# Two-layer hybrid step: retention, window, differential and HGRN mixers plus FFN

A Trainium2 kernel in Tile, and a series of changes to it. Each change is traced through the code, then its result is given.

The kernel runs two layers over 640 tokens, 128 of context and 512 of latent, with 1024 features laid out on partitions. Dense products split weights and activations into two F32R parts and add three matmuls per 128-row block in PSUM. The mixers are Python generators that `Weave` steps in the letter order of `SCHEDULE`, while its slot counts check that shared buffers are free. Loads go through the sync queue. The Scalar and Vector engines evacuate PSUM, and with GpSimd they normalise and form the high and low parts. Tile derives the semaphores from tile accesses, and `run` adds NoSync edges that only fix the issue order of Tensor engine instructions.

## The inputs

The reference program's inputs, by name, type and shape:

~~~text
x_prompt: float32 [1, 128, 1024]
x_sample: float32 [1, 512, 1024]
state_ret: float32 [1, 2, 2, 4, 64, 64]
cache_win_k: float32 [1, 2, 2, 128, 64]
cache_win_v: float32 [1, 2, 2, 128, 64]
cache_diff_k: float32 [1, 2, 4, 2, 128, 32]
cache_diff_v: float32 [1, 2, 4, 128, 64]
state_hgrn: float32 [1, 2, 2, 4, 64, 64]
c: float32 [1, 1024]
c_ctx: float32 [1024]
norm1_g: float32 [2, 1024]
norm2_g: float32 [2, 1024]
w_ada: float32 [2, 1024, 6144]
b_ada: float32 [2, 6144]
w_in: float32 [2, 1024, 3584]
ret_decay: float32 [2, 2, 4]
ret_norm_g: float32 [2, 256]
win_q_norm: float32 [2, 64]
win_k_norm: float32 [2, 64]
win_sink: float32 [2, 4]
diff_q_norm: float32 [2, 32]
diff_k_norm: float32 [2, 32]
diff_lambda: float32 [2, 4, 32]
diff_norm_g: float32 [2, 256]
hgrn_lb_logits: float32 [2, 2, 256]
hgrn_norm_g: float32 [2, 256]
w_out: float32 [2, 1024, 1024]
w_ffn_in: float32 [2, 1024, 5632]
w_ffn_out: float32 [2, 2816, 1024]
~~~

## The kernel

This version passes the check below. Parts that the changes do not touch are left out, as marked.

~~~python
import math
from contextlib import ExitStack, contextmanager
import numpy as np
import concourse.bass as bass
import concourse.tile as tile
from concourse import mybir
from concourse._compat import with_exitstack
F32 = mybir.dt.float32
F32R = mybir.dt.float32r
U8 = mybir.dt.uint8
AF = mybir.ActivationFunctionType
ALU = mybir.AluOpType
AX = mybir.AxisListType
P = 128
DM = 1024
KT = DM // P
DEPTH = 2
CTX = 128
LAT = 512
TOK = CTX + LAT
HALF = TOK // 2
HD = 64
NH = 4
FFN = 2816
GROUPS = (8, 8, 4, 2)
EPS = 1e-6
LATE = 300
MIXERS = dict(H0="0A", H1="1B", R0="2C", R1="3D", D0="4E", D1="5F", W="6G")
SCHEDULE = ('0a0a0a0a0aAaA2aA2aA2aA2aACaACaAC3aAC3aAC3aAC3aACDaACDaACDaCDaCDaCDaCaCDaACDaACDaADaADaAD1aD1aD1aD1aD1aBaB4aB4aB4aBEaBE5aBE5aBE5aBEFaBEFaBEFaBEFaBEFaBEFaBEFaBEF6BEF6BE6BE6ABCDEFGoEFGoEFGoEFGoEFoEFoEFEFEFEFEFEFEFEFEFEFEFEFEFEFEFGoEFGoFGFGFGFGFGFGoghoghoghoghghghghghghghghghghghghgh', '0a0a0a0a0aAaA2aA2aA2aA2aACaACaAC3aAC3aAC3aAC3aACDaACDaACDaCDaCDaCDaCaCDaACDaACDaADaADaAD1aD1aD1aD1aD1BB4B4B4BEBE5BE5BE5BEFBEFBEFBEFBEFBEFBEFBEF6BEF6BE6BE6ABCDEFGoEFGoEFGoEFGoEFoEFoEFEFEFEFEFEFEFEFEFEFEFEFEFEFEFGoEFGoFGFGFGFGFGFGoghoghoghoghghghghghghghghghghghghgh')
LN_LO = 2.0 ** -50
LEVELS = (1, 2, 4, 8, 16, 32, 64)
DELTA_W = LAT + 384
KEYS = TOK + P
RET0, WIN0, DIF0, HGR0 = 0, 2, 4, 6
FT = FFN // P
OUT_ORDER = (6, 7, 0, 1, 4, 5, 2, 3)
OUT_K = (HGR0, HGR0 + 1, RET0, RET0 + 1, DIF0, DIF0 + 1, WIN0, WIN0 + 1)
TABLE = {AF.Exp: "natural_log_exp_and_others", AF.Ln: "natural_log_exp_and_others",
         AF.Silu: "silu_and_others", AF.Sigmoid: "sigmoid_and_others"}
HID_TAGS = (("h_qg", 1), ("h_kk", 1), ("h_PR", 1), ("h_XY", 1), ("land", 2), ("land", 2), ("st", 4), ("st", 4))
SLOTS = dict(h_qg=1, h_PR=1, h_kk=1, h_XY=1, h_at=1, vraw=1, vtok=3, h_QK=2, O=1, land=2, st=4, kst=2, tz=2, vc=3,
             hT=0, n_sq=2, mH=0, mR=0, g1=0, mD=0, x0=1, x1=1, x2=1, x3=1, x4=1, x5=1, x6=1, x7=1)
IN_TILES = dict(H0=(18, 20, 22, 24, 26), H1=(19, 21, 23, 25, 27), R0=(0, 2, 4, 6), R1=(1, 3, 5, 7),
                D0=(12, 14, 16), D1=(13, 15, 17), W=(10, 11, 8, 9))
def in_order(l):
    left = {letters[0]: list(IN_TILES[m]) for m, letters in MIXERS.items()}
    return [left[c].pop(0) for c in SCHEDULE[l] if c in left]
class Weave:
    def __init__(self, slots):
        self.slots = dict(slots)
        self.chains = {}
    def start(self, name, gen):
        self.chains[name] = [gen, None]
    def take(self, need):
        for t, n in need.items():
            self.slots[t] -= n
            assert self.slots[t] >= 0, t
    def give(self, **held):
        for t, n in held.items():
            self.slots[t] += n
    def step(self, name):
        g = self.chains[name]
        self.take(g[1] or {})
        try:
            g[1] = next(g[0])
        except StopIteration:
            del self.chains[name]
    def run(self, schedule, jobs):
        for name in schedule:
            if name in jobs:
                need, fn = jobs[name].pop(0)
                self.take(need)
                fn()
            else:
                self.step(name)
        assert not self.chains and not any(jobs.values()), (self.chains, jobs)
@with_exitstack
def hybrid_step(ctx: ExitStack, tc: tile.TileContext, i, o):
    nc = tc.nc
    PSUM = bass.MemoryType.PSUM
    cst = ctx.enter_context(tc.tile_pool(name="cst", bufs=1))
    lay = ctx.enter_context(tc.tile_pool(name="lay", bufs=1))
    big = ctx.enter_context(tc.tile_pool(name="big", bufs=1))
    wp = ctx.enter_context(tc.tile_pool(name="wp", bufs=3))
    dr = ctx.enter_context(tc.tile_pool(name="dr", bufs=1, space=bass.MemoryType.DRAM))
    wk = ctx.enter_context(tc.tile_pool(name="wk", bufs=1))
    psp = ctx.enter_context(tc.tile_pool(name="psp", bufs=1, space=PSUM))
    V, S, G, T, DMA = nc.vector, nc.scalar, nc.gpsimd, nc.tensor, nc.sync
    weave = Weave(SLOTS)
    run_ = {"on": False, "last": None}
    def in_run(fn):
        if not run_["on"]:
            return fn()
        if run_["last"] is None:
            run_["last"] = fn()
            return run_["last"]
        with tc.high_priority():
            e = fn()
        no_sync(e, run_["last"])
        run_["last"] = e
        return e
    @contextmanager
    def run():
        if run_["on"]:
            yield
            return
        run_.update(on=True, last=None)
        yield
        run_.update(on=False, last=None)
    def no_sync(inst, other, reason="issue order"):
        tc.add_manual_dep(inst.ins, other.ins.name,
                          mybir.DependencyInfo(mybir.DependencyClass.NoSync, mybir.DependencyReason.DATA),
                          reason=reason)
    def mm(out, lhsT, rhs, start=True, stop=True):
        return in_run(lambda: T.matmul(out, lhsT=lhsT, rhs=rhs, start=start, stop=stop))
    def tp(out, in_, idn):
        return in_run(lambda: T.transpose(out, in_, idn))
    def load_const(name, shape, dt=F32):
        t = cst.tile(shape, dt, name=name)
        DMA.dma_start(out=t, in_=i[name])
        return t
    def ps_acc():
        return psp.tile([P, 512], F32, tag="acc", name="acc", bufs=2)
    def ps_s():
        return psp.tile([P, 2, 512], F32, tag="S", name="S", bufs=2)
    def ps_t():
        return psp.tile([P, 512], F32, tag="T", name="T", bufs=1)
    def ps_o():
        return psp.tile([P, 512], F32, tag="O", name="O", bufs=1)
    def pair(tag, bufs, dt=F32):
        return wk.tile([P, 2, TOK], dt, tag=tag, name=tag, bufs=bufs)
    def landing():
        t = wk.tile([P, TOK + KEYS], F32, tag="land", name="land", bufs=2)
        return t[:, 0:TOK], t[:, TOK:]
    def one(tag, bufs, cols=TOK, dt=F32):
        return wk.tile([P, cols], dt, tag=tag, name=tag, bufs=bufs)
    def t512(cols=LAT):
        return one("t512", 3, cols)
    def spare():
        return big.tile([P, 2, TOK], F32, tag="hT", name="hT", bufs=8)
    def small(cols, tag, bufs=4):
        return wk.tile([P, cols], F32, tag=tag, name=tag, bufs=bufs)
    table = {"kind": None, "seen": [], "open": None}
    def act(out, in_, func, **kw):
        kind = TABLE[func]
        if table["kind"] != kind:
            p = S.preload_act_table_set(kind)
            for e in table["seen"]:
                no_sync(p, e)
            table.update(kind=kind, seen=[], open=p)
        e = S.activation(out, in_, func, **kw)
        no_sync(e, table["open"])
        table["seen"].append(e)
    def r32(ap):
        return ap.bitcast(F32)
    cT = cst.tile([P, KT, 32], F32, name="cT")
    G.memset(cT, 0.0)
    craw = cst.tile([P, KT, 2], F32, name="craw")
    DMA.dma_start(out=craw, in_=i["cond"])
    act(cT[:, :, 0:2], craw, AF.Silu)
    def x_tile(k):
        return big.tile([P, TOK], F32, tag=f"x{k}", name=f"x{k}", bufs=1)
    def load_x(l, k):
        t = x_tile(k)
        DMA.dma_start(out=t, in_=i["xT"][k] if l == 0 else xs[k])
        return t
    xs = [dr.tile([P, TOK], F32, tag=f"xs{k}", name=f"xs{k}") for k in range(KT)]
# ... lines 168 to 170 left out
    eps = cst.tile([P, 1], F32, name="eps")
# ... lines 172 to 174 left out
    AHEAD = 2
# ... lines 176 to 194 left out
    def raw_tile():
        return wp.tile([P, KT, P], F32, tag="raw", name="raw", bufs=2)
    def load_w(src, nk):
        raw = raw_tile()
        w = wp.tile([P, 2, KT, P], F32R, tag="w", name="w", bufs=3)
        DMA.dma_start(out=raw[:, 0:nk], in_=src)
        S.copy(w[:, 0, 0:nk], raw[:, 0:nk])
        V.tensor_tensor(out=w[:, 1, 0:nk], in0=raw[:, 0:nk], in1=r32(w[:, 0, 0:nk]), op=ALU.subtract)
        return w
    state = {"used": 0}
    def prefetch(n):
        while len(loaded) < min(len(queue), n):
            loaded.append(load_w(*queue[len(loaded)]))
    def next_w():
        j = state["used"]
        state["used"] += 1
        prefetch(j + 1 + AHEAD)
        w, loaded[j] = loaded[j], None
        return w, queue[j][1]
    def dense_half(w, k0, xs_, evac, hf, ps):
        nk = len(xs_)
        sl = slice(hf * HALF, (hf + 1) * HALF)
        for k in range(nk):
            with run():
                mm(ps, w[:, 0, k0 + k], xs_[k][:, 0, sl], start=(k == 0), stop=False)
                mm(ps, w[:, 0, k0 + k], xs_[k][:, 1, sl], start=False, stop=False)
                mm(ps, w[:, 1, k0 + k], xs_[k][:, 0, sl], start=False, stop=(k == nk - 1))
        evac(hf, sl, ps)
    def dense(xs_, evac, wide=False):
        w, nk = next_w()
        big_ps = ps_s() if wide else None
        for hf in range(2):
            dense_half(w, 0, xs_[:nk], evac, hf, (big_ps[:, hf] if wide else ps_acc())[:, 0:HALF])
    def dense_by_half(xs_, evac, norm, x=None):
        ws = [next_w()[0] for _ in range(2)]
        for hf in range(2):
            for n in range(KT):
                dense_half(ws[n // 4], 2 * (n % 4), xs_, evac(n), hf, ps_acc()[:, 0:HALF])
                if norm:
                    norm.add(n, hf, x)
            if norm:
                norm.root(hf)
        if norm:
            norm.hs.extend(new_h())
            for hf in range(2):
                norm.scale(hf, x)
                norm.shift(hf)
    biases = [None]
    def ada(l, r, mod, room, keep):
        box = {}
        def products(ps, raw, k, start, stop):
            view = raw.rearrange("p b (j q) -> p b j q", q=32)
            with run():
                for j in range(4):
                    mm(ps[32 * j:32 * j + 32, 0:256], cT[:, k, :], view[:, :, j, :], start=start, stop=stop)
        def load(k):
            box[k] = room()
            DMA.dma_start(out=box[k], in_=i["w_ada"][l, r, k])
        def step(k):
            if k == 0 and not keep:
                load(0)
            if keep:
                load(k)
            elif k + 1 < KT:
                load(k + 1)
            raw = box.pop(k)
            if k == 0 and r == 1:
                biases[0] = load_lay(l, "b_ada", [P, 6, KT])
            if k == 0:
                box["sum"] = wk.tile([P, 256], F32, tag="ada", name="ada", bufs=1)
                box["ps"] = ps_o() if keep else None
            sb = box["sum"]
            if keep:
                products(box["ps"], raw, k, k == 0, k == KT - 1)
                if k == KT - 1:
                    S.copy(sb, box["ps"][:, 0:256])
            else:
                ps = ps_t()
                products(ps, raw, k, True, True)
                if k == 0:
                    S.copy(sb, ps[:, 0:256])
                else:
                    V.tensor_tensor(out=sb, in0=sb, in1=ps[:, 0:256], op=ALU.add)
            if k == KT - 1:
                if r == 2:
                    weave.give(g1=1)
                tr = t512()[:, 0:256]
                V.transpose(out=tr, in_=sb)
                V.tensor_tensor(out=mod[:, r], in0=tr.rearrange("p (b c) -> p b c", c=32)[:, :, 0:2],
                                in1=biases[0][:, r, :, None].to_broadcast([P, KT, 2]), op=ALU.add)
        return [lambda k=k: step(k) for k in range(KT)]
    def mod_scale(mod, r, g):
        sc = lay.tile([P, KT, 2], F32, tag=f"sc{r}", name=f"sc{r}", bufs=1)
        V.tensor_scalar(out=sc, in0=mod[:, r], scalar1=-1.0, scalar2=-1.0, op0=ALU.mult, op1=ALU.add)
        V.tensor_tensor(out=sc, in0=sc, in1=g[:, :, None].to_broadcast([P, KT, 2]), op=ALU.mult)
        return sc
    def block_norm(src, blk, spread, n, apply):
        yield dict(n_sq=1)
        sq = one("n_sq", 2)
        S.activation(sq, src, AF.Square)
        rows = [slice(64 * u, 64 * u + 64) for u in range(2)]
        sums = ps_t()[:, 0:HALF]
        with run():
            for u in range(2):
                mm(sums[rows[u]], blk, sq[:, u * HALF:(u + 1) * HALF])
        y, t = sq[:, 0:HALF], sq[:, HALF:TOK]
        rstd(sums, y, t, n)
        yield
        ps = ps_s()[:, :, 0:HALF]
        with run():
            for u in range(2):
                mm(ps[:, u], spread[rows[u]], y[rows[u]])
        apply(ps)
        weave.give(n_sq=1)
    def in_halves(t):
        return t.rearrange("p (u t) -> p u t", u=2)
    def rstd(ps, y, t, n):
        act(y, ps, AF.Ln, scale=1.0 / n, bias=eps)
        act(y, y, AF.Exp, scale=-0.5)
        S.activation(t, y, AF.Square, scale=math.sqrt(0.5 / n))
        V.scalar_tensor_tensor(out=t, in0=ps, scalar=EPS * n, in1=t, op0=ALU.add, op1=ALU.mult)
        V.scalar_tensor_tensor(out=y, in0=t, scalar=-1.5, in1=y, op0=ALU.add, op1=ALU.mult)
    def new_h():
        return [big.tile([P, 2, TOK], F32R, tag="hT", name="hT", bufs=8) for _ in range(KT)]
    class Norm:
        CUTS = ((0, 0, CTX), (1, CTX, HALF)), ((1, HALF, TOK),)
        def __init__(self, sc, mod, r_sh, hs):
            self.sc, self.mod, self.r_sh, self.hs = sc, mod, r_sh, hs
            self.sums = [None, None]
            self.count = [0, 0]
            self.y = [None, None]
        def add(self, k, hf, x):
            sl = slice(hf * HALF, (hf + 1) * HALF)
            if self.count[hf] == 0:
                self.sums[hf] = one(("n_sq", "vtok")[hf], (2, 3)[hf]).rearrange("p (u t) -> p u t", u=2)
            j = self.count[hf]
            self.count[hf] += 1
            a = self.sums[hf][:, j % 2]
            sq = t512()[:, 0:HALF] if j > 1 else a
            S.activation(sq, x[k][:, sl], AF.Square)
            if j > 1:
                (V, G)[j % 2].tensor_tensor(out=a, in0=a, in1=sq, op=ALU.add)
        def root(self, hf):
            ps = ps_t()[:, 0:HALF]
            for j in range(2):
                mm(ps, ones, self.sums[hf][:, j], start=(j == 0), stop=(j == 1))
            if hf == 0:
                self.ys = one("n_sq", 2)
            self.y[hf] = self.ys[:, hf * HALF:(hf + 1) * HALF]
            rstd(ps, self.y[hf], self.sums[hf][:, 0], DM)
        def scale(self, hf, x):
            if hf == 0:
                self.ts = [pair("h_QK", 2) for _ in range(2)] + [pair("h_at", 1), pair("h_XY", 1)]
            for k in range(KT):
                for c, a, b in self.CUTS[hf]:
                    V.scalar_tensor_tensor(out=self.ts[k // 2][:, k % 2, a:b], in0=x[k][:, a:b],
                                           scalar=self.sc[:, k, c:c + 1],
                                           in1=self.y[hf][:, a - hf * HALF:b - hf * HALF],
                                           op0=ALU.mult, op1=ALU.mult)
        def shift(self, hf):
            for k in range(KT):
                h, t = self.hs[k], self.ts[k // 2][:, k % 2]
                for c, a, b in self.CUTS[hf]:
                    sh = self.mod[:, self.r_sh, k, c:c + 1]
                    S.activation(h[:, 0, a:b], t[:, a:b], AF.Identity, bias=sh)
                    V.scalar_tensor_tensor(out=h[:, 1, a:b], in0=t[:, a:b], scalar=sh, in1=r32(h[:, 0, a:b]),
                                           op0=ALU.add, op1=ALU.subtract)
    def qk_norm(raw, gain, blk, n):
        return block_norm(raw, *blk, n, lambda y: V.scalar_tensor_tensor(
            out=in_halves(raw), in0=in_halves(raw), scalar=gain, in1=y, op0=ALU.mult, op1=ALU.mult))
    def finish_mix(ob, gain, gate):
        def apply(y):
            V.scalar_tensor_tensor(out=in_halves(ob), in0=in_halves(ob), scalar=gain, in1=y, op0=ALU.mult, op1=ALU.mult)
            if gate is not None:
                V.tensor_tensor(out=ob, in0=ob, in1=gate, op=ALU.mult)
        return block_norm(ob, *blk64, HD, apply)
    def split_mix(ob):
        m = big.tile([P, 2, TOK], F32R, tag="hT", name="hT", bufs=8)
        S.copy(m[:, 0], ob)
        V.tensor_tensor(out=m[:, 1], in0=ob, in1=r32(m[:, 0]), op=ALU.subtract)
        return m
    def to_tok(src):
        dst = wk.tile([P, 5, P], F32, tag="vtok", name="vtok", bufs=3)
        for c0, c1 in ((0, 4), (4, 5)):
            ps = ps_t()
            with run():
                for c in range(c0, c1):
                    tp(ps[:, (c - c0) * P:(c - c0 + 1) * P], src[:, c * P:(c + 1) * P], ident)
            S.copy(dst[:, c0:c1], ps[:, 0:(c1 - c0) * P].rearrange("p (c f) -> p c f", f=P))
        return dst
    def apply_rope(lat, ti):
        half = 16 >> (ti // 2)
        sw = t512()
        V.stream_shuffle(sw, lat, mask=[p ^ half for p in range(32)])
        V.tensor_tensor(out=lat, in0=lat, in1=rope[:, ti], op=ALU.mult)
        V.tensor_tensor(out=sw, in0=sw, in1=rope[:, ti + 1], op=ALU.mult)
        V.tensor_tensor(out=lat, in0=lat, in1=sw, op=ALU.add)
    def parts(src, tag, bufs, cols):
        t = wk.tile([P, 2, cols], F32R, tag=tag, name=tag, bufs=bufs)
        S.copy(t[:, 0], src)
        G.tensor_tensor(out=t[:, 1], in0=src, in1=r32(t[:, 0]), op=ALU.subtract)
        return t
    def q_parts(src):
        return parts(src, "st", 4, TOK)
    def k_parts(src):
        return parts(src, "kst", 2, src.shape[1])
    def scores(ps, cols, K, kc, Q, qc, rows):
        with run():
            for n, (kp, qp) in enumerate(((0, 0), (0, 1), (1, 0))):
                for r, p in reversed(list(zip(rows, ps))):
                    mm(p[:, cols], K[r, kp, kc], Q[r, qp, qc], start=(n == 0), stop=(n == 2))
    def copy_to(dst):
        return lambda hf, sl, ps: S.copy(dst[:, sl], ps)
    def silu_gate(g):
        t = one("n_sq", 2)
        act(t, g, AF.Sigmoid)
        G.tensor_tensor(out=g, in0=g, in1=t, op=ALU.mult)
    def hgrn(l, hp, lb, gain, ms):
        qg, PR = pair("h_qg", 1), pair("h_PR", 1)
        vraw = one("vraw", 1)
        q, gate = qg[:, 0], qg[:, 1]
        jobs = [lambda j=j, d=d: in_tile(copy_to(d))
                for j, d in enumerate((q, PR[:, 0], PR[:, 1], vraw, gate))]
        return jobs, lambda: hgrn_chain(l, hp, qg, PR, vraw, lb, gain, ms)
    H_LAND = dict(h_qg=1, h_PR=1, vraw=1)
    def hgrn_chain(l, hp, qg, PR, vraw, lb, gain, ms):
# ... lines 421 to 426 left out
        XY = pair("h_XY", 1)
# ... lines 428 to 466 left out
        for li, h in enumerate(LEVELS):
            yield dict(h_QK=1)
            def sp(t):
                return t.rearrange("p (n u h) -> p n u h", u=2, h=h)
            qk = pair("h_QK", 2)
            Q, K = qk[:, 0], qk[:, 1]
# ... lines 473 to 507 left out
        KE = pair("h_QK", 2)
        act(KE, XY, AF.Exp)
        V.tensor_tensor(out=KE, in0=KE, in1=kk, op=ALU.mult)
        QE = pair("h_QK", 2)
# ... lines 512 to 515 left out
        for d in range(2):
            yield dict(O=1)
            s0 = wk.tile([P, HD], F32, tag=f"h_s{d}", name=f"h_s{d}", bufs=4)
# ... lines 519 to 521 left out
            for n_, c in enumerate((0,) + order[:3]):
                ps = ps_t()
                tp(ps[:, 0:P], KE[:, d, c * P:(c + 1) * P], ident)
                kt_ = wk.tile([P, P], F32, tag="ktok", name="ktok", bufs=2)
# ... lines 526 to 529 left out
                sn = wk.tile([P, HD], F32, tag=tg, name=tg, bufs=bf)
# ... lines 531 to 567 left out
    def retention(l, rp, ra, gain, ms):
        (q, k), gate, vraw = landing(), x_tile(R_GATE[rp]), one("vraw", 1)
        k = k[:, 0:TOK]
        jobs = [lambda: in_tile(copy_to(q)),
                lambda: in_tile(lambda hf, sl, ps: S.mul(k[:, sl], ps, HD ** -0.5)),
                lambda: in_tile(copy_to(vraw)),
                lambda: in_tile(copy_to(gate))]
        return jobs, lambda: ret_chain(l, rp, q, k, gate, vraw, ra, gain, ms)
    R_GATE = (DIF0 + 1, HGR0 + 1)
    def ret_chain(l, rp, q, k, gate, vraw, ra, gain, ms):
# ... lines 578 to 587 left out
        K, Q = k_parts(k), q_parts(q)
# ... lines 589 to 592 left out
        for d in range(2):
            kg = wk.tile([P, P], F32, tag="ktok", name="ktok", bufs=2)
# ... lines 595 to 601 left out
        so = wk.tile([P, 2, HD], F32, tag="r_so", name="r_so", bufs=1)
# ... lines 603 to 607 left out
        s0 = wk.tile([P, 2, HD], F32, tag="r_s0", name="r_s0", bufs=1)
# ... lines 609 to 667 left out
    def diff(l, dp, dg, neglam, gain, ms):
        (q, k), vraw = landing(), one("vraw", 1)
        jobs = [lambda: in_tile(copy_to(q)), lambda: in_tile(copy_to(k)), lambda: in_tile(copy_to(vraw))]
        return jobs, lambda: diff_chain(l, dp, q, k, vraw, dg, neglam, gain, ms)
    D_LAND = dict(land=1, vraw=1)
    def diff_chain(l, dp, q, k, vraw, dg, neglam, gain, ms):
# ... lines 674 to 678 left out
        vc = wk.tile([P, P], F32, tag="vc", name="vc", bufs=3)
        DMA.dma_start(out=vc, in_=i["c_dv"][l, dp])
        yield from qk_norm(k[:, 0:TOK], dg[:, 1:2], blk32, 32)
        DMA.dma_start(out=o["dk"][l, dp], in_=k[:, 0:CTX])
        apply_rope(k[:, CTX:TOK], 2)
        yield
        yield from qk_norm(q, dg[:, 0:1], blk32, 32)
        apply_rope(q[:, CTX:TOK], 2)
        yield dict(st=1, kst=1)
        K, Q = k_parts(k), q_parts(q)
        weave.give(land=1)
        scale = 32 ** -0.5
        held = {"st": 1, "kst": 1, f"x{DIF0 + dp}": 1}
        more = {} if dp else {"tz": 2, f"x{WIN0}": 1, f"x{WIN0 + 1}": 1}
        held.update(more)
        yield {f"x{DIF0 + dp}": 1, **more}
        ob = x_tile(DIF0 + dp)
        def soft(qt, a):
            nk = 1 if qt == 0 else 5
            if dp:
                pp = spare()
                pp = [pp[:, m] for m in range(2)]
            elif a:
                pp = [one("tz", 2, TOK) for m in range(2)]
            else:
                pp = [x_tile(WIN0 + m) for m in range(2)]
            ss = small(2, "d_ss")
            W = nk * P
            hw = P if qt == 0 else HALF
            nh = 1 if qt == 0 else 2
            pss = [ps_s() for _ in range(2)]
            rows = [slice(32 * (2 * a + m), 32 * (2 * a + m) + 32) for m in range(2)]
            with run():
                for hf in range(nh):
                    c0 = 0 if qt == 0 else CTX + hf * HALF
                    scores([ps[:, hf] for ps in pss], slice(0, hw), Q, slice(qt * P, (qt + 1) * P),
                           K, slice(c0, c0 + hw), rows)
            for m in range(2):
                ps = pss[m]
                m1, nb = small(1, "d_m1"), small(1, "d_nb")
                V.tensor_reduce(out=m1, in_=ps[:, 0:nh, 0:hw], axis=AX.XY, op=ALU.max)
                V.tensor_scalar(out=nb, in0=m1, scalar1=-scale, scalar2=None, op0=ALU.mult)
                act(pp[m][:, 0:W].rearrange("p (u t) -> p u t", u=nh), ps[:, 0:nh, 0:hw], AF.Exp, scale=scale, bias=nb, accum_out=ss[:, m:m + 1])
            rr = small(2, "d_rr")
            V.reciprocal(rr, ss)
            V.tensor_scalar(out=rr[:, 1:2], in0=rr[:, 1:2], scalar1=neglam, scalar2=None, op0=ALU.mult)
            p0, p1 = pp[0][:, 0:W], pp[1][:, 0:W]
            S.mul(p1, p1, rr[:, 1:2])
            V.scalar_tensor_tensor(out=p0, in0=p0, scalar=rr[:, 0:1], in1=p1, op0=ALU.mult, op1=ALU.add)
            return pp
        def turn(qt, a, soft_):
            nk = 1 if qt == 0 else 5
            p0, pt = soft_
            for k0, k1 in (((0, 1),) if qt == 0 else ((0, 4), (4, 5))):
                ps = ps_t()
                with run():
                    for k in range(k0, k1):
                        tp(ps[:, (k - k0) * P:(k - k0 + 1) * P], p0[:, k * P:(k + 1) * P], ident)
                S.copy(pt[:, k0 * P:k1 * P], ps[:, 0:(k1 - k0) * P])
            return pt
        def pv(qt, pts):
            nk = 1 if qt == 0 else 5
            po = ps_o()
            with run():
                for k in reversed(range(nk)):
                    for a in (1, 0):
                        r = slice(64 * a, 64 * a + 64)
                        v = vtok[:, 0, r] if qt == 0 else vtok[:, 1 + k, r] if k < 4 else vc[:, r]
                        mm(po[r, 0:P], v, pts[a][:, k * P:(k + 1) * P], start=(k == nk - 1), stop=(k == 0))
            S.copy(ob[:, qt * P:(qt + 1) * P], po[:, 0:P])
# ... lines 749 to 766 left out
        weave.give(mD=1)
    def window(l, wg, sink, ms):
        kv, qq = landing(), landing()
        dst = (kv[1], kv[0], qq[0], qq[1])
        jobs = [lambda d=d: in_tile(copy_to(d)) for d in dst]
        return jobs, lambda: win_chain(l, *dst, wg, sink, ms)
    W_LAND = dict(land=2)
    def win_chain(l, k, v, q0, q1, wg, sink, ms):
# ... lines 775 to 777 left out
        vc = wk.tile([P, P], F32, tag="vc", name="vc", bufs=3)
# ... lines 779 to 784 left out
        K = k_parts(k)
# ... lines 786 to 794 left out
        yield {f"x{WIN0}": 1, f"x{WIN0 + 1}": 1}
        heads = [slice(64 * g, 64 * g + 64) for g in range(2)]
        plan = ((((0, P, 0),), (None, None), ("t0",)),
                (((P, 2 * P, 0), (TOK, P, 2 * P)), (None, 1), ("t1", "t2", "c")),
# ... lines 799 to 802 left out
        def soft(t, qt):
            keys, mk, vals = plan[qt]
            W = len(vals) * P
            ps = ps_s()
            with run():
                for k0, n, d0 in keys:
                    scores([ps[:, g] for g in range(2)], slice(d0, d0 + n), Qs[t], slice(qt * P, (qt + 1) * P),
                           K, slice(k0, k0 + n), heads)
            for e in range(2):
                if mk[e] is not None:
                    blk = ps[:, :, mk[e] * P:(mk[e] + 1) * P]
                    V.tensor_tensor(out=blk, in0=blk, in1=wmask[:, e:e + 1].to_broadcast([P, 2, P]), op=ALU.add)
            m = small(2, "w_m")
            V.tensor_reduce(out=m, in_=ps[:, :, 0:W], axis=AX.X, op=ALU.max)
            nb, es, ss = small(2, "w_nb"), small(2, "w_es"), small(2, "w_ss")
            hh = slice(2 * t, 2 * t + 2)
            V.scalar_tensor_tensor(out=nb, in0=m, scalar=-HD ** -0.5, in1=sink[:, 1, hh], op0=ALU.mult, op1=ALU.min)
            V.tensor_tensor(out=es, in0=nb, in1=sink[:, 0, hh], op=ALU.add)
            pp = spare()
            for u in range(2):
                act(pp[:, u, 0:W], ps[:, u, 0:W], AF.Exp, scale=HD ** -0.5, bias=nb[:, u:u + 1],
                             accum_out=ss[:, u:u + 1])
            act(es, es, AF.Exp)
            V.tensor_tensor(out=ss, in0=ss, in1=es, op=ALU.add)
            V.reciprocal(ss, ss)
            for u in range(2):
                V.tensor_scalar(out=pp[:, u, 0:W], in0=pp[:, u, 0:W], scalar1=ss[:, u:u + 1], scalar2=None,
                                op0=ALU.mult)
            return pp
        def turn(qt, pp):
            n = len(plan[qt][2])
            pts = []
            for u in range(2):
                ps = ps_t()
                with run():
                    for k in range(n):
                        tp(ps[:, k * P:(k + 1) * P], pp[:, u, k * P:(k + 1) * P], ident)
                pt = pp[:, u, 0:n * P]
                S.copy(pt, ps[:, 0:n * P])
                pts.append(pt)
            return pts
        def pv(t, qt, pts):
            vals = plan[qt][2]
            po = ps_o()
            n = len(vals)
            with run():
                for k in range(n):
                    for g in (1, 0):
                        v = vc[:, heads[g]] if vals[k] == "c" else vtok[:, int(vals[k][1]), heads[g]]
                        mm(po[heads[g], 0:P], v, pts[g][:, k * P:(k + 1) * P], start=(k == 0), stop=(k == n - 1))
            S.copy(obs[t][:, qt * P:(qt + 1) * P], po[:, 0:P])
        left = [2]
        def group(g):
# ... lines 856 to 869 left out
    def load_lay(l, name, shape):
        t = lay.tile(shape, F32, tag=name, name=name, bufs=1)
        DMA.dma_start(out=t, in_=i[name][l])
        return t
    def bcast(l, name, shape):
        t = lay.tile(shape, F32, tag=name, name=name, bufs=1)
        DMA.dma_start(out=t, in_=i[name][l].partition_broadcast(P))
        return t
    def new_mod():
        return lay.tile([P, 6, KT, 2], F32, tag="mod", name="mod", bufs=2)
    mod = new_mod()
    def layer_scalars(l):
# ... lines 882 to 887 left out
        for nm, src, shp in (("dd", rdd, [P, 2, 2]), ("hp", rdh, [P, 2, NH])):
            t = lay.tile(shp, F32, tag="ra_" + nm, name="ra_" + nm, bufs=1)
            act(t, src, AF.Exp)
            ra[nm] = t
        for nm, ends in (("sc", (-1.0, 1.0)), ("bi", (0.0, -(LAT + 1.0)))):
            t = lay.tile([P, 2, 2], F32, tag="ra_" + nm, name="ra_" + nm, bufs=1)
# ... lines 894 to 896 left out
        hn = lay.tile([P, 2, NH], F32, tag="ra_hn", name="ra_hn", bufs=1)
        V.tensor_scalar(out=hn, in0=ra["hp"], scalar1=-1.0, scalar2=None, op0=ALU.mult)
        ra["hn"] = hn
        gt = lay.tile([P, 2, NH], F32, tag="ra_g", name="ra_g", bufs=1)
# ... lines 901 to 904 left out
        sk = lay.tile([P, 2, NH], F32, tag="sink2", name="sink2", bufs=1)
# ... lines 906 to 909 left out
        dlp = lay.tile([P, 2, 32], F32, tag="dlp", name="dlp", bufs=1)
        dlv = dl.rearrange("p (a b) d -> p a b d", b=2)
        V.tensor_tensor(out=dlp, in0=dlv[:, :, 0], in1=dlv[:, :, 1], op=ALU.mult)
        dls = lay.tile([P, 4], F32, tag="dls", name="dls", bufs=1)
        V.tensor_reduce(out=dls[:, 0:2], in_=dlp, axis=AX.X, op=ALU.add)
        act(dls[:, 0:2], dls[:, 0:2], AF.Exp)
        V.tensor_tensor(out=dls[:, 2:3], in0=dls[:, 1:2], in1=dls[:, 0:1], op=ALU.subtract)
        V.tensor_scalar(out=dls[:, 3:4], in0=dls[:, 2:3], scalar1=-lam_init, scalar2=None, op0=ALU.add)
        neglam = dls[:, 3:4]
        dgn = lay.tile([P, 2], F32, tag="dgn", name="dgn", bufs=1)
# ... lines 920 to 924 left out
    for hf in range(2):
        for k in range(KT):
            norm.add(k, hf, x)
        norm.root(hf)
    def room(tag, bufs):
        return lambda: pair(tag, bufs).rearrange("p u t -> p (u t)")[:, 0:DM].rearrange("p (b t) -> p b t", t=P)
    for f in ada(0, 1, mod, room("st", 4), True):
        f()
    norm.sc = mod_scale(mod, 1, load_lay(0, "norm1", [P, KT]))
    hs = norm.hs = new_h()
    for hf in range(2):
        norm.scale(hf, x)
    prefetch(2)
    for f in ada(0, 0, mod, room("st", 4), True):
        f()
    for hf in range(2):
        norm.shift(hf)
    blk64 = load_const("blk64", [P, 64]), load_const("spr64", [P, P])
    blk32 = load_const("blk32", [P, 64]), load_const("spr32", [P, P])
    rope = load_const("rope", [P, 4, LAT])
    wmask = load_const("wmask", [P, 2, P])
    lmask = cst.tile([P, len(LEVELS), P], U8, name="lmask")
    lmf = pair("h_QK", 2).rearrange("p u t -> p (u t)")[:, 0:len(LEVELS) * P].rearrange("p (l t) -> p l t", t=P)
    DMA.dma_start(out=lmf, in_=i["lmask"])
    G.tensor_copy(lmask, lmf)
    pcol = load_const("pcol", [P, 2])
    lbl = cst.tile([P, DEPTH, 4], F32, name="lbl")
    DMA.dma_start(out=lbl, in_=i["hgrn_lb"])
    lmx = cst.tile([P, 4], F32, name="lmx")
    V.tensor_tensor(out=lmx, in0=lbl[:, 0], in1=lbl[:, 1], op=ALU.max)
    V.tensor_tensor(out=lbl, in0=lbl, in1=lmx[:, None, :].to_broadcast([P, DEPTH, 4]), op=ALU.subtract)
    act(lbl, lbl, AF.Exp)
    V.tensor_tensor(out=lmx, in0=lbl[:, 0], in1=lbl[:, 1], op=ALU.add)
    V.reciprocal(lmx, lmx)
    V.tensor_tensor(out=lbl, in0=lbl, in1=lmx[:, None, :].to_broadcast([P, DEPTH, 4]), op=ALU.mult)
    lba = cst.tile([P, DEPTH, 4, 2], F32, name="lba")
    V.tensor_tensor(out=lba[:, 0, :, 0], in0=lbl[:, 0], in1=lbl[:, 0], op=ALU.subtract)
    V.tensor_tensor(out=lmx, in0=lbl[:, 0], in1=lbl[:, 1], op=ALU.add)
    V.tensor_tensor(out=lba[:, 1, :, 0], in0=lmx, in1=lbl[:, 1], op=ALU.subtract)
    V.tensor_scalar(out=lba[:, :, :, 1], in0=lba[:, :, :, 0], scalar1=-1.0, scalar2=1.0, op0=ALU.mult, op1=ALU.add)
    small_l = layer_scalars(0)
    for l in range(DEPTH):
# ... lines 967 to 969 left out
        mixers = dict(
# ... lines 971 to 976 left out
            W=(W_LAND, lambda: window(l, qkg[:, 0:2], sk, ms)))
# ... lines 978 to 980 left out
        for m, (job_name, chain) in MIXERS.items():
            land, build = mixers[m]
            box = []
            def job(j, build=build, box=box, chain=chain, last=len(IN_TILES[m]) - 1):
                if j == 0:
                    box.extend(build())
                left[0] -= 1
                box[0][j]()
                if j == last:
                    weave.start(chain, box[1]())
                if not left[0]:
                    weave.give(hT=8)
# ... lines 993 to 999 left out
        def residual(n, r, to=None):
            def ev(hf, sl, ps):
                for c, (a, b) in enumerate(((0, CTX), (CTX, TOK))):
                    a2, b2 = max(a, sl.start), min(b, sl.stop)
                    if a2 < b2:
                        V.scalar_tensor_tensor(out=(to or x)[n][:, a2:b2], in0=ps[:, a2 - sl.start:b2 - sl.start],
                                               scalar=mod[:, r, n, c:c + 1], in1=x[n][:, a2:b2],
                                               op0=ALU.mult, op1=ALU.add)
            return ev
# ... lines 1009 to 1054 left out
        for gi, gn in enumerate(GROUPS):
            if gi < 3:
                hid = []
            for j in range(gn):
# ... lines 1059 to 1061 left out
                def ev(hf, sl, ps):
                    V.tensor_tensor(out=sg[:, sl], in0=sg[:, sl], in1=ps, op=ALU.mult)
                    S.copy(ht[:, 0, sl], sg[:, sl])
                    V.tensor_tensor(out=ht[:, 1, sl], in0=sg[:, sl], in1=r32(ht[:, 0, sl]), op=ALU.subtract)
                dense(h2, ev, wide=(gi == 0 and j == 0))
                hid.append(ht)
            if gi < 2:
# ... lines 1069 to 1072 left out
        if l + 1 < DEPTH:
            small_l = layer_scalars(l + 1)
            sc1 = mod_scale(mod_n, 1, load_lay(l + 1, "norm1", [P, KT]))
            hs = []
        dense_by_half(hid[4:], lambda n: residual(n, 5), Norm(sc1, mod_n, 0, hs) if l + 1 < DEPTH else None, x)
        for hf in range(2):
            sl = slice(hf * HALF, (hf + 1) * HALF)
            for k in range(KT):
                DMA.dma_start(out=(o["yT"] if l == DEPTH - 1 else xs)[k][:, sl], in_=x[k][:, sl])
        if l + 1 < DEPTH:
            mod = mod_n
def _tables():
    f = np.float32
    t = {}
    t["ident"] = np.eye(P, dtype=f)
    t["ones"] = np.ones((P, P), f)
    p_ = np.arange(P)
    for w in (64, 32):
        t[f"blk{w}"] = (p_[:, None] // w == np.arange(64)).astype(f)
        t[f"spr{w}"] = (p_[:, None] % 64 == p_ // w).astype(f)
    tok = np.arange(LAT)
    row, col = (tok // 64).astype(f), (tok % 64).astype(f)
    rope = np.zeros((P, 4, LAT), f)
    for base, half in ((0, 16), (2, 8)):
        inv = (np.float32(10000.0) ** (-np.arange(half, dtype=f) / f(half))).astype(f)
        for p in range(P):
            ax, h, k = (p // (2 * half)) % 2, (p // half) % 2, p % half
            ang = ((row if ax == 0 else col) * inv[k]).astype(f).astype(np.float64)
            rope[p, base] = np.cos(ang)
            rope[p, base + 1] = np.sin(ang) * (-1.0 if h == 0 else 1.0)
    t["rope"] = rope
    j, c = np.arange(P)[:, None], np.arange(P)[None, :]
    big = f(-1e30)
    L = np.where(c >= j, f(0), big).astype(f)
    R = np.where(c <= j, f(0), big).astype(f)
    t["wmask"] = np.stack([L, R], axis=1)
    lm = np.zeros((P, len(LEVELS), P), f)
    for li, h in enumerate(LEVELS):
        lm[:, li] = ((j // (2 * h)) == (c // (2 * h))) & ((j // h) != (c // h))
    t["lmask"] = lm
    t["pcol"] = np.stack([P - 1 - p_, p_], axis=1).astype(f)
    return t
def _layout(a):
    L = DEPTH
# ... lines 1117 to 1127 left out
    def tiles(w):
        k, n = w.shape[1:]
        return w.reshape(L, k // P, P, n // P, P).transpose(0, 3, 2, 1, 4)
# ... lines 1131 to 1145 left out
    d["qkg"] = np.stack([np.tile(a[n], (1, P // a[n].shape[1])) for n in ("win_q_norm", "win_k_norm", "diff_q_norm", "diff_k_norm")], -1)
# ... lines 1147 to 1159 left out
_OUTS = {"yT": (KT, P, TOK), "s_ret": (DEPTH, 2, P, 2, 64), "s_hgrn": (DEPTH, 2, 2, P, 64),
         "wk": (DEPTH, P, P), "wv": (DEPTH, P, P), "dk": (DEPTH, 2, P, P), "dv": (DEPTH, 2, P, P)}
def _unlayout(r):
    L = DEPTH
    y = np.ascontiguousarray(r["yT"].reshape(DM, TOK).T)
    s_ret = r["s_ret"].transpose(0, 3, 1, 2, 4).reshape(L, 2, NH, 64, 64)
    wk = r["wk"].reshape(L, 2, 64, P).transpose(0, 1, 3, 2)
    wv = r["wv"].reshape(L, 2, 64, P).transpose(0, 1, 3, 2)
    dk = r["dk"].reshape(L, 4, 2, 32, P).transpose(0, 1, 2, 4, 3)
    dv = r["dv"].reshape(L, 4, 64, P).transpose(0, 1, 3, 2)
    out = (y[None, :CTX], y[None, CTX:], s_ret[None], wk[None], wv[None], dk[None], dv[None], r["s_hgrn"].reshape(1, L, 2, NH, 64, 64))
    return tuple(np.ascontiguousarray(v) for v in out)
def kernel(**inputs):
    import concourse.bacc as bacc
    from concourse.bass_utils import run_bass_kernel_spmd
    arrays = _layout({k: np.asarray(v) for k, v in inputs.items()})
    nc = bacc.Bacc("TRN2", target_bir_lowering=False, num_devices=1, dynamic_dma_scratch_size=1024)
    ins = {k: nc.dram_tensor(f"in_{k}", v.shape, mybir.dt.from_np(v.dtype), kind="ExternalInput").ap()
           for k, v in arrays.items()}
    outs = {k: nc.dram_tensor(f"out_{k}", s, F32, kind="ExternalOutput").ap() for k, s in _OUTS.items()}
    with tile.TileContext(nc) as tc:
        hybrid_step(tc, ins, outs)
    res = run_bass_kernel_spmd(nc, [{f"in_{k}": v for k, v in arrays.items()}], core_ids=[0]).results[0]
    return _unlayout({k: np.asarray(res[f"out_{k}"]) for k in _OUTS})
~~~

## The check

Each version is built for the chip and then run in the instruction-level simulator with its race detector on. The run must end, and the outputs must be finite and agree with the reference within bounds. A version can fail by a data race (a PSUM bank conflict among them), a semaphore race, a deadlock, NaN or inf, wrong values, a read of memory that it has not written, or a refusal by the build. The simulator fills memory that was never written with NaN and refuses most reads of bytes that still belong to an earlier tile. Tile gives a tile its slot at its first write; tiles of one tag take their slots in the order in which the code first writes them, while other ready work may be reordered; a deadlock over slots is found when the kernel is built.

## Change 1, to the kernel above

~~~diff
--- before.py
+++ after.py
@@ -289,21 +289,22 @@
         V.tensor_tensor(out=sc, in0=sc, in1=g[:, :, None].to_broadcast([P, KT, 2]), op=ALU.mult)
         return sc
     def block_norm(src, blk, spread, n, apply):
+        w = TOK // 4
         yield dict(n_sq=1)
         sq = one("n_sq", 2)
         S.activation(sq, src, AF.Square)
-        rows = [slice(64 * u, 64 * u + 64) for u in range(2)]
-        sums = ps_t()[:, 0:HALF]
+        sums = ps_t()[:, 0:w]
         with run():
-            for u in range(2):
-                mm(sums[rows[u]], blk, sq[:, u * HALF:(u + 1) * HALF])
-        y, t = sq[:, 0:HALF], sq[:, HALF:TOK]
+            for c in range(4):
+                mm(sums[32 * c:32 * c + 32], blk, sq[:, c * w:(c + 1) * w])
+        y, t = sq[:, 0:w], sq[:, w:2 * w]
         rstd(sums, y, t, n)
         yield
         ps = ps_s()[:, :, 0:HALF]
         with run():
-            for u in range(2):
-                mm(ps[:, u], spread[rows[u]], y[rows[u]])
+            for c in (0, 2, 1, 3):
+                r = slice(32 * c, 32 * c + 32)
+                mm(ps[:, c // 2, c % 2 * w:(c % 2 + 1) * w], spread[r], y[r])
         apply(ps)
         weave.give(n_sq=1)
     def in_halves(t):
@@ -939,8 +940,8 @@
         f()
     for hf in range(2):
         norm.shift(hf)
-    blk64 = load_const("blk64", [P, 64]), load_const("spr64", [P, P])
-    blk32 = load_const("blk32", [P, 64]), load_const("spr32", [P, P])
+    blk64 = load_const("blk64", [P, 32]), load_const("spr64", [P, P])
+    blk32 = load_const("blk32", [P, 32]), load_const("spr32", [P, P])
     rope = load_const("rope", [P, 4, LAT])
     wmask = load_const("wmask", [P, 2, P])
     lmask = cst.tile([P, len(LEVELS), P], U8, name="lmask")
@@ -1088,8 +1089,8 @@
     t["ones"] = np.ones((P, P), f)
     p_ = np.arange(P)
     for w in (64, 32):
-        t[f"blk{w}"] = (p_[:, None] // w == np.arange(64)).astype(f)
-        t[f"spr{w}"] = (p_[:, None] % 64 == p_ // w).astype(f)
+        t[f"blk{w}"] = (p_[:, None] // w == np.arange(32)).astype(f)
+        t[f"spr{w}"] = (p_[:, None] % 32 == p_ // w).astype(f)
     tok = np.arange(LAT)
     row, col = (tok // 64).astype(f), (tok % 64).astype(f)
     rope = np.zeros((P, 4, LAT), f)
~~~

The change makes `block_norm` work on four quarters of the tokens in 32-partition groups instead of two halves in 64-partition groups, and reshapes the `blk` and `spr` tables to match. Two things are to be checked: whether `blk` and `spread[r]` return each quarter's factors to the rows and columns that `apply` reads, and whether the four row groups' matmuls can share the two banks of `ps` safely.

`blk` has a one where p // w == j, so quarter `c` leaves the sum of group j in row 32c + j of `sums`. These four matmuls contract all 128 partitions and write separate quadrants. `spread[r]` has a one where p % 32 == m // w, so output row m takes row 32c + m // w of `y`. Its columns sit in bank `c // 2` at offset `c % 2 * w`, which is token 160c, the layout `apply` reads. The first place holds.

`spread[r]` and `y[r]` start at partitions 0, 32, 64 and 96, so the second group uses four row tiles, each writing all 128 output partitions. Row tile 0 (`c` = 0) writes columns 0 to 159 of the first bank; row tile 32 (`c` = 1) writes columns 160 to 319 of the same bank. `run` joins them by `no_sync` only: issue order, no wait. The Trainium skill's page "PSUM — Partial Sum Buffer" forbids such simultaneous writes to one bank and quadrant. Row tiles start about 4 ns apart, so `c` = 1, third in the order, starts about 8 ns after `c` = 0, while 160 columns take 67 ns at 2.4 GHz, so the writes collide.

Verdict: it fails with a data race.

Result: the version failed with a data race.

~~~text
PsumBankConflict: PSUM bank conflict (core 0): PE WRITE(S_2017) and the earlier PE WRITE(S_2017) both use PSUM bank 4, partitions 0-31, and nothing orders them: the earlier instruction is PE instruction #1032 and engine PE is only synchronized with PE instructions through #1007. PSUM collision: two Tensor Engine matmuls from different row tiles (stationary operands at SBUF partitions 0 and 32, tiling mode 32x128) write the same PSUM bank quadrant (partitions 0-127 and 0-127) without ordering. The PE array runs different row tiles of one tiling mode concurrently; on trn2 this is NRT error 1004 (PSUM_COLLISION) at 4 or more fp32 columns per matmul and silently wrong sums at 1-2 columns. Order the two with a semaphore wait, or put them on different banks. (neuron-cc's scheduler fences such pairs, in a pass concourse does not run; Tile serializes the accesses to each PSUM bank.)
[cut]
~~~

## Change 2, to the kernel above

~~~diff
--- before.py
+++ after.py
@@ -242,39 +242,28 @@
     biases = [None]
     def ada(l, r, mod, room, keep):
         box = {}
-        def products(ps, raw, k, start, stop):
-            view = raw.rearrange("p b (j q) -> p b j q", q=32)
-            with run():
-                for j in range(4):
-                    mm(ps[32 * j:32 * j + 32, 0:256], cT[:, k, :], view[:, :, j, :], start=start, stop=stop)
         def load(k):
             box[k] = room()
             DMA.dma_start(out=box[k], in_=i["w_ada"][l, r, k])
         def step(k):
-            if k == 0 and not keep:
-                load(0)
-            if keep:
-                load(k)
-            elif k + 1 < KT:
-                load(k + 1)
-            raw = box.pop(k)
-            if k == 0 and r == 1:
-                biases[0] = load_lay(l, "b_ada", [P, 6, KT])
+            for k_ in (k,) if keep else (k, k + 1):
+                if k_ < KT and k_ not in box:
+                    load(k_)
             if k == 0:
+                if r == 1:
+                    biases[0] = load_lay(l, "b_ada", [P, 6, KT])
                 box["sum"] = wk.tile([P, 256], F32, tag="ada", name="ada", bufs=1)
                 box["ps"] = ps_o() if keep else None
-            sb = box["sum"]
-            if keep:
-                products(box["ps"], raw, k, k == 0, k == KT - 1)
-                if k == KT - 1:
-                    S.copy(sb, box["ps"][:, 0:256])
-            else:
-                ps = ps_t()
-                products(ps, raw, k, True, True)
-                if k == 0:
-                    S.copy(sb, ps[:, 0:256])
-                else:
-                    V.tensor_tensor(out=sb, in0=sb, in1=ps[:, 0:256], op=ALU.add)
+            sb, ps = box["sum"], box["ps"] if keep else ps_t()
+            view = box.pop(k).rearrange("p b (j q) -> p b j q", q=32)
+            with run():
+                for j in range(4):
+                    mm(ps[32 * j:32 * j + 32, 0:256], cT[:, k, :], view[:, :, j, :],
+                       start=(k == 0 or not keep), stop=(k == KT - 1 or not keep))
+            if keep and k == KT - 1 or not keep and k == 0:
+                S.copy(sb, ps[:, 0:256])
+            elif not keep:
+                V.tensor_tensor(out=sb, in0=sb, in1=ps[:, 0:256], op=ALU.add)
             if k == KT - 1:
                 if r == 2:
                     weave.give(g1=1)
~~~

The change folds `products` into `step` inside `ada`, and merges the separate branches for loading, accumulation flags and copying to `sb` into shared conditions. Two things are to be checked: whether each `k` is loaded into `box` exactly once and before its `box.pop(k)`, and whether `start`, `stop` and the copy-or-add choice give the right sum in `sb` for both values of `keep`.

With `keep` true the loop runs over `(k,)`. Key `k` is absent on entry, so step `k` loads it once and `box.pop(k)` removes it. With `keep` false, step 0 loads 0 and 1 and pops 0. Step `k` then finds `k` present, loads `k + 1` and pops `k`; step 7 finds 7 and skips 8 because `k_ < KT` fails. Both cases make eight loads, each before its pop, with at most two blocks in `box`. The string keys "sum" and "ps" never match an integer.

The conditional in `sb, ps = ...` binds only to the second value, so `keep` uses the single `ps_o()` tile for all eight steps. There `start` is true only at `k` = 0 and `stop` only at 7, and the four `j` write separate 32-partition quadrants, so eight products accumulate and one `S.copy` at 7 moves them. Without `keep`, both flags are true on a fresh `ps_t()`; step 0 copies and steps 1 to 7 take the `elif` and add. `sb` holds all eight terms either way.

Verdict: it passes the check.

Result: the version passed the check.

## Change 3, to the kernel above

~~~diff
--- before.py
+++ after.py
@@ -199,7 +199,7 @@
         w = wp.tile([P, 2, KT, P], F32R, tag="w", name="w", bufs=3)
         DMA.dma_start(out=raw[:, 0:nk], in_=src)
         S.copy(w[:, 0, 0:nk], raw[:, 0:nk])
-        V.tensor_tensor(out=w[:, 1, 0:nk], in0=raw[:, 0:nk], in1=r32(w[:, 0, 0:nk]), op=ALU.subtract)
+        G.tensor_tensor(out=w[:, 1, 0:nk], in0=raw[:, 0:nk], in1=r32(w[:, 0, 0:nk]), op=ALU.subtract)
         return w
     state = {"used": 0}
     def prefetch(n):
~~~

The change moves the subtraction in `load_w` that writes the low part `w[:, 1, 0:nk]` from the Vector engine to GpSimd. Two things are to be checked: whether `raw` and `w` are operands that GpSimd can read and write with the same result, and whether the slots of tags `raw` and `w` are still released without a cyclic wait when GpSimd is one of their users.

`raw` and `w` come from pool `wp`, which names no PSUM space, so both lie in SBUF, where GpSimd can read and write. The operands are `raw[:, 0:nk]` and `r32(w[:, 0, 0:nk])`, viewed as fp32. GpSimd's elementwise path computes in fp32, and `w[:, 1, 0:nk]` is the same F32R destination, so the low part is the same difference.

`raw` is first written by the DMA and `w` by `S.copy`; the subtraction claims neither slot. It waits for these two writes, and Tile holds a `raw` slot until both of its readers end. `w` has 3 slots. In `dense_by_half`, two `next_w()` calls with `AHEAD = 2` can request tile j + 3 while j is unread, so that `S.copy` waits for the last matmul on j. Those matmuls need the subtractions of j and j + 1, never that of j + 3. The latter becomes ready only after its copy, while the `G` additions of `Norm.add` for `hf` = 0, which `norm.root(0)` needs, follow matmuls issued before the last one on j, and Tile can issue ready work first. The kernel above already relies on this: the same subtraction on `V` has to let the `residual` evacuations of `acc` pass. No circle closes.

Verdict: it passes the check.

Result: the version passed the check.

## Change 4, to the kernel above

~~~diff
--- before.py
+++ after.py
@@ -387,8 +387,8 @@
         sw = t512()
         V.stream_shuffle(sw, lat, mask=[p ^ half for p in range(32)])
         V.tensor_tensor(out=lat, in0=lat, in1=rope[:, ti], op=ALU.mult)
-        V.tensor_tensor(out=sw, in0=sw, in1=rope[:, ti + 1], op=ALU.mult)
-        V.tensor_tensor(out=lat, in0=lat, in1=sw, op=ALU.add)
+        G.tensor_tensor(out=sw, in0=sw, in1=rope[:, ti + 1], op=ALU.mult)
+        G.tensor_tensor(out=lat, in0=lat, in1=sw, op=ALU.add)
     def parts(src, tag, bufs, cols):
         t = wk.tile([P, 2, cols], F32R, tag=tag, name=tag, bufs=bufs)
         S.copy(t[:, 0], src)
~~~

The change moves the last two steps of `apply_rope`, the product of `sw` with the sine table and the addition into `lat`, from the Vector engine to GpSimd. Two things are to be checked: whether `lat`, `sw` and `rope` all lie in memory that GpSimd can access, and whether the in-place addition into `lat` is ordered after the Vector engine's writes of `lat` and `sw` and before later readers.

`lat` is a slice such as `k[:, CTX:TOK]` of the "land" tile in pool `wk`, `sw` is a `t512` tile of the same pool, and `rope` is a tile of `cst`. None of these pools names PSUM, so every operand of the two `G.tensor_tensor` calls is in SBUF, 512 fp32 columns wide.

`V.stream_shuffle` reads `lat` and writes `sw`; the Vector product then rewrites `lat`. GpSimd's product reads the shuffled `sw`, and its addition reads the rewritten `lat`. Tile tracks these dependencies and emits the waits between engines. Between the two GpSimd instructions, each core touches only its own 16 partitions in order, so the cross-core hazard on the Trainium skill's page "GPSIMD Engine Reference" does not arise.

In `diff_chain` the later readers are `k_parts(k)` and `q_parts(q)`, traced after `apply_rope`, so their `S.copy` waits for the addition. The DMA to `o["dk"]` reads columns 0 to 127, disjoint from 128 to 639. The `sw` slot is released only after the addition, which waits on nothing later. Order and values hold.

Verdict: it passes the check.

Result: the version passed the check.
